# A change to a kernel

A Trainium2 kernel in raw Bass. Each change is traced through the code before it is run; then its result is given, and at the end why.

## The inputs

From the reference program:

~~~python
D_MODEL = 2048
BATCH = 1
SEQ = 256
DEPTH = 1
CHUNK = 128
A_GROUPS = 8
A_WIDTH = 1024
A_GROUP_DIM = A_WIDTH // A_GROUPS
B_HEADS = 8
B_HEAD_DIM = 128
B_WIDTH = B_HEADS * B_HEAD_DIM
Q_BLOCK = 128
N_EXPERTS = 32
TOP_K = 4
D_EXPERT = 512
SWIGLU_LIMIT = 7.0
SWIGLU_ALPHA = 1.702
DEEPNORM_ALPHA = (2.0 * DEPTH) ** 0.25
DEEPNORM_BETA = (8.0 * DEPTH) ** -0.25
LN_EPS = 1e-5
NEG_INF = -1e30
IN_SPLITS = (A_WIDTH, 2 * A_WIDTH, 2 * A_WIDTH + B_WIDTH, 2 * A_WIDTH + 2 * B_WIDTH,
             2 * A_WIDTH + 3 * B_WIDTH, 2 * A_WIDTH + 3 * B_WIDTH + B_HEADS,
             2 * A_WIDTH + 3 * B_WIDTH + B_HEADS + D_MODEL)
IN_COLS = 2 * A_WIDTH + 3 * B_WIDTH + B_HEADS + 2 * D_MODEL
kernel_name = "hybrid_sgu_fox_moe_deepnorm_adaln"
_drawn_inputs = setup_inputs
def setup_inputs(seed: int = 0) -> dict:
    key = jax.random.key(seed)
    ks = jax.random.split(key, 24)
    L, D, E, F = DEPTH, D_MODEL, N_EXPERTS, D_EXPERT
    def nrm(k, shape, scale):
        return jax.random.normal(k, shape, jnp.float32) * scale
    tril = jnp.tril(jnp.ones((CHUNK, CHUNK), jnp.float32))
    return {
        "x": nrm(ks[0], (BATCH, SEQ, D), 1.0),
        "c": nrm(ks[1], (BATCH, D), 1.0),
        "w_ada": nrm(ks[2], (L, D, 6 * D), 0.1 * D ** -0.5),
        "b_ada": nrm(ks[3], (L, 6 * D), 0.02),
        "w_in": nrm(ks[4], (L, D, IN_COLS), D ** -0.5),
        "b_f": 2.0 + nrm(ks[5], (L, B_HEADS), 0.5),
        "sgu_ln_g": 1.0 + nrm(ks[6], (L, A_GROUPS, A_GROUP_DIM), 0.02),
        "spatial_w": tril * nrm(ks[7], (L, A_GROUPS, CHUNK, CHUNK), CHUNK ** -0.5),
        "spatial_b": 1.0 + nrm(ks[8], (L, A_GROUPS, CHUNK), 0.02),
        "w_proj_a": nrm(ks[9], (L, A_WIDTH, D), A_WIDTH ** -0.5),
        "w_proj_b": nrm(ks[10], (L, B_WIDTH, D), B_WIDTH ** -0.5),
        "w_o": nrm(ks[11], (L, D, D), DEEPNORM_BETA * D ** -0.5),
        "ln1_g": 1.0 + nrm(ks[12], (L, D), 0.02),
        "ln1_b": nrm(ks[13], (L, D), 0.02),
        "router_w": nrm(ks[14], (L, D, E), D ** -0.5),
        "router_b": nrm(ks[15], (L, E), 0.01),
        "w_gate": nrm(ks[16], (L, E, D, F), D ** -0.5),
        "b_gate": nrm(ks[17], (L, E, F), 0.02),
        "w_up": nrm(ks[18], (L, E, D, F), D ** -0.5),
        "b_up": nrm(ks[19], (L, E, F), 0.02),
        "w_down": nrm(ks[20], (L, E, F, D), DEEPNORM_BETA * F ** -0.5),
        "b_down": nrm(ks[21], (L, E, D), 0.02),
        "ln2_g": 1.0 + nrm(ks[22], (L, D), 0.02),
        "ln2_b": nrm(ks[23], (L, D), 0.02),
    }
def setup_inputs(seed=0):
    import zlib
    import numpy as np
    out = dict(_drawn_inputs(seed))
    spreads = {}
    factors = {'sgu_ln_g': 5.105,
     'spatial_b': 7.315,
     'router_b': 2.717,
     'b_gate': 8.0,
     'b_up': 8.0,
     'b_down': 6.401,
     'ln2_g': 2.831,
     'ln2_b': 2.879}
    for name, (base, spread) in spreads.items():
        noise = np.random.default_rng([zlib.crc32(name.encode()), seed]).standard_normal(out[name].shape)
        drawn = base * np.exp(spread * noise) if base else spread * noise
        out[name] = __import__('jax').numpy.asarray(drawn.astype(out[name].dtype))
    for name, factor in factors.items():
        out[name] = (out[name] * factor).astype(out[name].dtype)
    return out
~~~

## The kernel

This version passes the check below. Parts that the changes do not touch are left out, as marked.

~~~python
from contextlib import ExitStack
import concourse.bass as bass
from concourse import mybir
F32 = mybir.dt.float32
F32R = mybir.dt.float32r
I32 = mybir.dt.int32
U32 = mybir.dt.uint32
ALU = mybir.AluOpType
ACT = mybir.ActivationFunctionType
AX = mybir.AxisListType
P = 128
D = 2048
SEQ = 256
TB = SEQ // P
KD = D // P
AW = 1024
HEADS = 8
E = 32
# ... lines 19 to 27 left out
COLS = 512
# ... lines 29 to 32 left out
GA = 10
GG = 8
F_COL = GA * COLS
RAW_SLOTS = 6
EXP_SLOTS = 8
# ... lines 38 to 41 left out
KPU = 4
PAIRS = E // 2
KB = 1024
U_, V_, Q_, K_, VB_ = 0, AW, 2 * AW, 3 * AW, 4 * AW
NADA1 = 2 * KD
NPROJ = D // COLS
def layer(nc, A, mod_dram, x1_dram, out):
    ctx = ExitStack()
    with ctx:
        def sem(name):
            return ctx.enter_context(nc.semaphore(name))
# ... lines 53 to 56 left out
        def place(name, shape, dt=F32, at=None):
            size = 4
            for n in shape[1:]:
                size *= n
            size = (size + 31) // 32 * 32
            if at is None:
                at = cursor[0]
                cursor[0] += size
            assert at + size <= room, (name, at + size, room)
            return nc.alloc_sbuf_tensor_at(name, shape, dt, offset=base + at)
        raw = [place(f"raw{s}", [P, KPU, COLS]) for s in range(RAW_SLOTS)]
        x = place("x", [P, TB, D])
# ... lines 69 to 92 left out
        hT = place("hT", [P, KD, SEQ])
        zA = place("zA", [P, TB, F_COL])
        zG = place("zG", [P, TB, GG * COLS])
        acc = place("acc", [P, 4, D])
        tmp = place("tmp", [P, 2, 1536])
        condT = place("condT", [P, KD])
        bada2 = place("bada2", [64, P])
        modrow = place("modrow", [64, P])
# ... lines 101 to 112 left out
        o_hT = phase
        o_zA = o_hT + 16 * KB
        o_zG = o_zA + 40 * KB
        o_acc = o_zG + 32 * KB
        o_tmp = o_acc + 32 * KB
        o_end = o_tmp + 12 * KB
        acc1 = place("acc1", [P, 2, D], at=o_zG)
        mask3 = place("mask3", [P, 3, P])
        cumT = place("cumT", [HEADS, SEQ])
        probs = tmp[:, 1, :].rearrange("p (h c) -> p h c", h=4)
        probsT = tmp[:, 0, :].rearrange("p (h c) -> p h c", h=4)
        wsT = tmp[:, 0, 0:HEADS * P].rearrange("p (g t) -> p g t", g=HEADS)
        lng = tmp[:, 1, 0:AW]
        ws_raw = place("ws_raw", [P, HEADS, P], at=o_acc)
        c_rows = place("c_rows", [KD, P], at=o_acc + 4 * KB)
        bada_rows = place("bada_rows", [2 * KD, P], at=o_acc + 5 * KB)
# ... lines 129 to 134 stand in the diff
        h2T = place("h2T", [P, KD, SEQ], at=o_zG + 16 * KB)
        rw = place("rw", [P, KD, E], at=o_tmp)
        bdown = place("bdown", [E, D], at=o_hT + 112 * KB)
        logit = place("logit", [P, TB, E], at=o_tmp + 2 * KB)
        mask = place("mask", [P, TB, E], at=o_tmp + 2 * KB + 256)
# ... lines 140 to 145 left out
        combT = place("combT", [E, SEQ], at=o_hT + 136 * KB)
        N96 = OVER * E
        o_over = o_hT + 16 * KB
        pc96 = place("pc96", [P, 2 * TB, N96], at=o_over)
        mask96 = place("mask96", [P, TB, N96], at=o_over + 2 * KB)
        pc96T = place("pc96T", [N96, 2 * SEQ], at=o_over + 3 * KB)
# ... lines 152 to 156 left out
        out_acc = place("out_acc", [P, TB, D], at=o_hT + 16 * KB)
        hi = [place(f"hi{s}", [P, KPU, COLS], F32R, at=o_hT + (32 + 8 * s) * KB) for s in range(HI_SLOTS)]
        lo = [place(f"lo{s}", [P, KPU, COLS], F32R, at=o_hT + o * KB) for s, o in enumerate((0, 8, 64, 72))]
        raw += [place(f"raw{6 + s}", [P, KPU, COLS], at=o_hT + o * KB) for s, o in enumerate((104, 80))]
        y = place("y", [P, D], at=o_hT + 112 * KB)
        hsel = place("hsel", [P, KD, P], F32R, at=o_hT + 120 * KB)
        gu_sb = place("gu_sb", [P, 2, FE], at=o_hT + 128 * KB)
        gate_up_T = gu_sb[:, 0, :]
        act = place("act", [P, FC * SLOTS], at=o_hT + 132 * KB)
        sel = place("sel", [P, TB, P], at=o_hT + 133 * KB)
        selw = place("selw", [P, TB, P], at=o_hT + 134 * KB)
        selwT = place("selwT", [P, SEQ], at=o_hT + 135 * KB)
        pair = place("pair", [P, KD, P], at=RAW_SLOTS * 8 * KB)
        x1_back = place("x1_back", [P, D], at=o_hT + 56 * KB)
        g2_row, ln2g, ln2b = [place(f"row_{n}", [P, D], at=o_hT + (32 + 8 * i) * KB) for i, n in enumerate(["g2", "ln2g", "ln2b"])]
        bank = ctx.enter_context(nc.psum_tensor("bank", [P, 8, COLS], F32))
# ... lines 173 to 175 left out
        landed = [sem(f"landed{s}") for s in range(EXP_SLOTS)]
# ... lines 177 to 196 left out
        ada2_done = sem("ada2_done")
# ... lines 198 to 200 left out
        main_used = sem("main_used")
# ... lines 202 to 217 left out
        scores_done = sem("scores_done")
        max_done = sem("max_done")
        exp_done = sem("exp_done")
        probs_done = sem("probs_done")
        pT_done = sem("pT_done")
# ... lines 223 to 228 stand in the diff
        cols2_copied = sem("cols2_copied")
        modT_done = sem("modT_done")
        modrow_done = sem("modrow_done")
        mod_stored = sem("mod_stored")
        merged_done = sem("merged_done")
        mT_done = sem("mT_done")
        mT_copied = sem("mT_copied")
        row_in = {n: sem(f"in_{n}") for n in ("g1", "ln1g", "ln1b", "sc2", "sh2", "rw", "rb", "bdown", "g2", "ln2g", "ln2b")}
# ... lines 237 to 296 left out
        def win_unit(g, u, gates=False):
            col = g * COLS + (HEADS if gates else 0)
            return A["w_in"][0, u * COLS:(u + 1) * COLS, bass.ds(col, COLS)].rearrange("(k p) f -> p k f", p=P)
        def square_unit(w, n, u):
            return w[0, u * COLS:(u + 1) * COLS, n * COLS:(n + 1) * COLS].rearrange("(k p) f -> p k f", p=P)
        def gu_unit(e, i):
            w = A["w_gate"] if i % 2 == 0 else A["w_up"]
            r = (i // 2) * KPU * P
            return w[0, e, r:r + KPU * P, :].rearrange("(k p) f -> p k f", p=P)
        def down_unit(e, c):
            return A["w_down"][0, e, c * P:(c + 1) * P, :].rearrange("p (n f) -> p n f", n=KPU)
        def flat(slot):
            return slot[:, :, :].rearrange("p k f -> p (k f)")
        MAIN_FILLS = NADA1 // RAW_SLOTS
        ADA_FILLS = NADA1 // RAW_SLOTS + 1
# ... lines 312 to 319 left out
        EXP_FILLS = [ADA_FILLS + 2 * KD] * 2 + [MAIN_FILLS + GA + GG + 2 * NPROJ] * 4 + [0] * 2
        GM = GA + GG
        block = ctx.enter_context(nc.Block())
        @block.sync
        def _(sp):
            def ada1_load(i, m):
                sp.dma_start(flat(raw[m]), ada_unit(3 * i + m // 2, m % 2)).then_inc(landed[m], 16)
            for m in range(RAW_SLOTS):
                ada1_load(0, m)
            with sp.Fori(1, NADA1 // RAW_SLOTS) as i:
                for m in range(RAW_SLOTS):
                    sp.wait_ge(ada1_done, i * RAW_SLOTS + m - 5)
                    ada1_load(i, m)
            for m in range(2):
                sp.wait_ge(ada1_done, NADA1 - 2 + m - 5)
                ada1_load(NADA1 // RAW_SLOTS, m)
            def mixer_loads(g, gates, ada):
                first = isinstance(g, int) and g == 0
                for u in range(4):
                    if first:
                        sp.wait_ge(ada1_done, NADA1 - RAW_SLOTS + u + 1)
                    else:
                        sp.wait_ge(main_used, 4 * g + u - 3)
                    sp.dma_start(raw[2 + u][:, :, :], win_unit(g, u, gates)).then_inc(landed[2 + u], 16)
                    if ada:
                        j = u
                        if first and j < 2:
                            sp.wait_ge(ada1_done, NADA1 - 1 + j)
                        else:
                            sp.wait_ge(ada2_done, 4 * g + j - 1)
                        sp.dma_start(flat(raw[j % 2]), ada_unit(g, 2 + j)).then_inc(landed[j % 2], 16)
            mixer_loads(0, False, True)
            with sp.Fori(1, GA) as g:
                mixer_loads(g, False, True)
            for g in range(GA, GM):
                mixer_loads(g, True, g < KD)
            for n in range(NPROJ):
                for u in range(4):
                    sp.wait_ge(main_used, 4 * (GM + n) + u - 3)
                    w = A["w_proj_a"] if u < 2 else A["w_proj_b"]
                    sp.dma_start(raw[2 + u][:, :, :], square_unit(w, n, u % 2)).then_inc(landed[2 + u], 16)
            for n in range(NPROJ):
                for u in range(4):
                    sp.wait_ge(main_used, 4 * (GM + NPROJ + n) + u - 3)
# ... lines 364 to 375 stand in the diff
            for i in range(GU // 2):
                sp.wait_ge(lo_ready, i + 1)
                task_load(i, gu_unit(1, i))
            def expert_of(X):
                return sp.value_load(task_i[0:1, bass.ds(X, 1)], min_val=0, max_val=E - 1)
            def await_slot(X, j):
                if j in DOWN_BEHIND:
                    sp.wait_ge(down_used, X * FC + (DOWN_BEHIND[j] + 1))
                else:
                    sp.wait_ge(lo_ready, X * GU + LO_BEHIND[j])
            def turn_loads(X, m, plan):
                experts = {k: expert_of(X + k) for k in sorted({k for k, _ in plan.values()})}
                for j, (k, i) in plan.items():
                    await_slot(X, j)
                    if (k == -1 and i == 0) or (k == 1 and i < 2):
                        sp.sem_inc(loads_begun, 1)
                    task_load((TURN * (m + 1) + j) % EXP_SLOTS, down_unit(experts[k], i) if k == -1 else gu_unit(experts[k], i))
            sp.wait_ge(tables_done, 1)
            turns = sp.value_load(turns_i[0:1, 0:1], min_val=PAIRS - 1, max_val=PAIRS - 1 + EXTRA // 2)
            with sp.Fori(0, turns) as q:
# ... lines 396 to 400 left out
            for c, j in enumerate(TAIL_DOWN):
                await_slot(last, j)
                if c == 0:
                    sp.sem_inc(loads_begun, 1)
                task_load((TURN + j) % EXP_SLOTS, down_unit(e, c))
            sp.wait_ge(unit_used, last * GU + GU)
            for name, dst, src in [("g2", g2_row, mod_dram[3 * KD:4 * KD, :].rearrange("k c -> (k c)")),
                                   ("ln2g", ln2g, A["ln2_g"][0, :]), ("ln2b", ln2b, A["ln2_b"][0, :])]:
                sp.dma_start(dst[:, :], src.partition_broadcast(P)).then_inc(row_in[name], 16)
            sp.wait_ge(x1_stored, 16)
            sp.dma_start(x1_back[:, :], x1_dram[:, :]).then_inc(x1_loaded, 16)
            for tb in range(TB):
                sp.wait_ge(out_ready, tb + 1)
                sp.dma_start(out[0, tb * P:(tb + 1) * P, :], out_acc[:, tb, :]).then_inc(out_stored, 16)
            sp.wait_ge(out_stored, 16 * TB)
        @block.gpsimd
        def _(pool):
            steps = [0]
            def chain(ins):
                steps[0] += 1
                ins.then_inc(pool_step, 1)
                pool.wait_ge(pool_step, steps[0])
# ... lines 423 to 440 left out
            for b in range(OVER):
                rows = slice(b * E, (b + 1) * E)
# ... lines 443 to 454 left out
            pool.wait_ge(modrow_done, 1)
            pool.dma_start(mod_dram[:, :], modrow[:, :]).then_inc(mod_stored, 16)
            pool.wait_ge(mod_stored, 16)
            pool.wait_ge(main_used, 4 * (GM + NPROJ))
            for name, dst, src in [("g1", g1_row, mod_dram[0:KD, :].rearrange("k c -> (k c)")),
# ... lines 460 to 463 left out
                if name == "ln1b":
                    pool.wait_ge(mT_done, 2 * NPROJ)
                pool.dma_start(dst[:, :], src.partition_broadcast(P)).then_inc(row_in[name], 16)
            pool.dma_start(rw[:, :, :], A["router_w"][0].rearrange("(k p) e -> p k e", p=P)).then_inc(row_in["rw"], 16)
            pool.dma_start(rb_row[:, :], A["router_b"][0:1, :]).then_inc(row_in["rb"], 16)
            pool.dma_start(bdown[:, :], A["b_down"][0]).then_inc(row_in["bdown"], 16)
# ... lines 470 to 473 left out
            for n in range(4):
                pool.memset(y[:, n * COLS:(n + 1) * COLS], 0.0).then_inc(y_filled, 1)
        @block.tensor
        def _(pe):
# ... lines 478 to 507 left out
            def main_unit(G, u):
                pe.wait_ge(landed[2 + u], (G + MAIN_FILLS + 1) * 16)
            def group(G, lhsT, banks):
                for u in range(4):
                    main_unit(G, u)
                    if isinstance(G, int) and G == 0:
                        pe.wait_ge(h_done, 4 * (u + 1))
                    for tb in range(TB):
                        for kk in range(KPU):
                            last = pe.matmul(bank[:, banks[tb], :], lhsT[:, u * KPU + kk, tb * P:(tb + 1) * P],
                                             raw[2 + u][:, kk, :], start=(u == 0 and kk == 0),
                                             stop=(u == 3 and kk == KPU - 1))
                    last.then_inc(main_used, 1)
            def win_group(G, parity):
                if not (isinstance(G, int) and G < 2):
                    pe.wait_ge(z_copied, G * 2 - 2)
                group(G, hT, [2 * parity, 2 * parity + 1])
# ... lines 525 to 531 left out
            for tb in range(TB):
                for k in range(KD):
                    pe.matmul(bank[:, 4, tb * HEADS:(tb + 1) * HEADS], hT[:, k, tb * P:(tb + 1) * P], wf[:, k, :],
# ... lines 535 to 537 left out
            def qkT(half):
                for h in range(4 * half, 4 * half + 4):
# ... lines 540 to 546 left out
                    for i, off in enumerate((Q_, Q_, K_, K_)):
                        last = T(bank[:, b, i * P:(i + 1) * P], zA[:, i % 2, off + h * P:off + (h + 1) * P])
                    last.then_inc(qkT_done, 1)
            def sgu():
# ... lines 551 to 553 left out
                for g in range(HEADS):
                    pe.matmul(bank[:, 4 + g // 2, (g % 2) * SEQ:(g % 2 + 1) * SEQ], wsT[:, g, :],
                              zA[:, 0:TB, V_ + g * P:V_ + (g + 1) * P], start=True, stop=True).then_inc(sgu_done, 1)
            def cumulate():
# ... lines 558 to 561 left out
                pe.matmul(bank[:, 4, HEADS:2 * HEADS], ones[:, :], l0, start=True, stop=False)
                pe.matmul(bank[:, 4, HEADS:2 * HEADS], tri_incl[:, :], l1, start=False, stop=True)
                pe.matmul(bank[0:HEADS, 5, 0:P], l0, tri_incl[:, :], start=True, stop=True)
                pe.matmul(bank[0:HEADS, 5, P:SEQ], l0, ones[:, :], start=True, stop=False)
                pe.matmul(bank[0:HEADS, 5, P:SEQ], l1, tri_incl[:, :], start=False, stop=True).then_inc(cum_done, 1)
            def scores(half):
# ... lines 568 to 573 stand in the diff
                        o = bank[:, 4 + hh, tb * P:tb * P + (tb + 1) * P]
                        pe.matmul(o, zA[:, tb, Q_ + h * P:Q_ + (h + 1) * P], zA[:, 0:tb + 1, K_ + h * P:K_ + (h + 1) * P],
                                  start=True, stop=False)
                        last = pe.matmul(o, ident[0:HEADS, h:h + 1].to_broadcast([HEADS, P]), cumT[:, 0:(tb + 1) * P],
                                         start=False, stop=True)
                    last.then_inc(scores_done, 1)
            def probsT_of(half):
                for hh in range(4):
                    pe.wait_ge(probs_done, 4 * half + hh + 1)
# ... lines 583 to 585 left out
            def oT(half):
                for hh in range(4):
                    h = 4 * half + hh
                    pe.wait_ge(pT_copied, h + 1)
                    pe.matmul(bank[:, 4 + hh, 0:SEQ], zA[:, 0, VB_ + h * P:VB_ + (h + 1) * P], probsT[:, hh, 0:SEQ],
                              start=True, stop=False)
                    pe.matmul(bank[:, 4 + hh, P:SEQ], zA[:, 1, VB_ + h * P:VB_ + (h + 1) * P], probsT[:, hh, SEQ:3 * P],
                              start=False, stop=True).then_inc(oT_done, 1)
            def yaT():
                pe.wait_ge(z_copied, 2 * GM)
                for b in range(4):
                    for i in range(4):
                        tb, c = i // 2, 2 * b + i % 2
                        last = T(bank[:, b, i * P:(i + 1) * P], zA[:, tb, U_ + c * P:U_ + (c + 1) * P])
                    last.then_inc(yaT_done, 1)
            after = {10: [lambda: qkT(0)], 11: [lambda: qkT(1)], 12: [sgu], 13: [cumulate], 14: [lambda: scores(0)],
                     15: [lambda: probsT_of(0)], 16: [lambda: oT(0), lambda: scores(1)],
                     17: [lambda: probsT_of(1), yaT, lambda: oT(1)]}
            for G in range(GA, GM):
                win_group(G, G % 2)
# ... lines 606 to 633 stand in the diff
                pe.wait_ge(merged_done, 2 * (n + 1))
                for b in range(2):
                    for i in range(4):
                        k, tb = 2 * b + i // 2, i % 2
                        last = T(bank[:, s + b, i * P:(i + 1) * P], zG[:, tb, n * COLS + k * P:n * COLS + (k + 1) * P])
                    last.then_inc(mT_done, 1)
            for n in range(NPROJ):
                project(n)
                if n == 0:
                    pe.wait_ge(cols2_copied, 1)
                    T(bank[0:4 * KD, 6, 0:P], modcol[:, :]).then_inc(modT_done, 1)
                if n:
                    mergedT(n - 1)
            mergedT(NPROJ - 1)
# ... lines 648 to 656 stand in the diff
                for b in range(4):
                    for i in range(4):
                        k = 4 * b + i
                        last = T(bank[:, 4 * tb + b, i * P:(i + 1) * P], h2[:, tb, k * P:(k + 1) * P])
                    last.then_inc(h2T_done, 1)
            for tb in range(TB):
                pe.wait_ge(h2T_copied, 4 * (tb + 1))
                if tb == 0:
                    pe.wait_ge(row_in["rw"], 16)
                    pe.wait_ge(row_in["rb"], 16)
# ... lines 667 to 689 left out
            def gather(g, pieces):
                for b in pieces:
# ... lines 692 to 695 left out
                    for c in range(4 * b, 4 * b + 4):
                        for tb in range(TB):
                            last = pe.matmul(bank[:, 6 + b % 2, (c % 4) * P:(c % 4 + 1) * P], h2[:, tb, c * P:(c + 1) * P],
# ... lines 699 to 708 left out
            def gate_and_up(X, i):
# ... lines 710 to 714 left out
                for kk in range(KPU):
                    for part in (hi[i % HI_SLOTS], lo[i % LO_SLOTS]):
                        last = pe.matmul(bank[:, i % 2, :], hsel[:, (i // 2) * KPU + kk, :], part[:, kk, :],
                                         start=(i < 2 and kk == 0 and part is hi[i % HI_SLOTS]),
                                         stop=(i >= GU - 2 and kk == KPU - 1 and part is lo[i % LO_SLOTS]))
# ... lines 720 to 726 left out
            def scatter(q, pieces):
                for i in pieces:
# ... lines 729 to 731 left out
                    pe.matmul(bank[:, 7 if i % 2 == 0 else 6, :], selwT[:, tb * P:(tb + 1) * P],
                              y[:, n * COLS:(n + 1) * COLS], start=True, stop=True).then_inc(scattered, 1)
# ... lines 734 to 738 left out
            def down(X, q, off, c):
# ... lines 740 to 743 left out
                pe.wait_ge(landed[s], (q * 3 + (off // EXP_SLOTS + EXP_FILLS[s] + 1)) * 16)
# ... lines 745 to 790 left out
            pe.wait_ge(row_in["bdown"], 16)
            for i in range(GU):
# ... lines 793 to 796 left out
                pe.matmul(bank[:, 4 + i % 2, :], combT[:, tb * P:(tb + 1) * P],
                          bdown[:, n * COLS:(n + 1) * COLS], start=True, stop=True).then_inc(bias_done, 1)
# ... lines 799 to 819 left out
        def _(act_):
            def copy(dst, src, **k):
                return act_.activation(dst, src, ACT.Copy, **k)
            act_.dma_start(c_rows[:, :], A["c"][0, :].rearrange("(k p) -> k p", p=P)).then_inc(c_loaded, 16)
            for dst, src in ((bada_rows[:, :], A["b_ada"][0, 0:2 * D].rearrange("(k p) -> k p", p=P)),
# ... lines 825 to 829 left out
                             (bada2[:, :], A["b_ada"][0, 2 * D:6 * D].rearrange("(k p) -> k p", p=P))):
# ... lines 831 to 833 left out
            act_.dma_start(wf[:, :, :], A["w_in"][0, :, F_COL:F_COL + HEADS].rearrange("(k p) f -> p k f", p=P)).then_inc(wf_loaded, 16)
            act_.wait_ge(cT_done, 1)
            copy(cT[:, 0, :], bank[:, 0, 0:KD]).then_inc(sig_c, 1)
            act_.activation(cT[:, 1, :], bank[:, 0, 0:KD], ACT.Sigmoid).then_inc(sig_c, 1)
            act_.wait_ge(rowsT_done, 1)
            copy(wsT[:, 0:4, :], bank[:, 2, :]).then_inc(rowsT_copied, 1)
            copy(wsT[:, 4:8, :], bank[:, 3, :]).then_inc(rowsT_copied, 1)
            copy(badaT[:, :], bank[:, 1, 0:2 * KD])
            copy(bsT[:, :], bank[:, 1, 32:32 + HEADS])
            copy(bgu[:, :, 0:FC], bank[:, 1, P:2 * P].rearrange("p (e c) -> p e c", e=E))
            copy(bgu[:, :, FC:2 * FC], bank[:, 1, 2 * P:3 * P].rearrange("p (e c) -> p e c", e=E)).then_inc(rowsT_copied, 1)
            for b in range(8):
                act_.wait_ge(xT_done, b + 1)
                copy(hT[:, 2 * b:2 * b + 2, :], bank[:, (4 + b) % 8, :]).then_inc(xT_copied, 1)
            def z_out(G, parity, dst, func):
                act_.wait_ge(main_used, G * 4 + 4)
                for tb in range(TB):
                    act_.activation(dst(tb), bank[:, 2 * parity + tb, :], func).then_inc(z_copied, 1)
            def zA_cols(G):
                return lambda tb: zA[:, tb, bass.ds(G * COLS, COLS)]
            with act_.Fori(0, 2) as i:
                for parity in range(2):
                    G = i * 2 + parity
# ... lines 857 to 861 left out
            with act_.Fori(3, 5) as i:
                for parity in range(2):
                    G = i * 2 + parity
# ... lines 865 to 871 left out
            def gate_out(G):
                z_out(G, G % 2, lambda tb: zG[:, tb, (G - GA) * COLS:(G - GA + 1) * COLS], ACT.Sigmoid)
            def qkT_out(half):
                for h in range(4 * half, 4 * half + 4):
                    act_.wait_ge(qkT_done, h + 1)
                    copy(zA[:, 0:TB, Q_ + h * P:Q_ + (h + 1) * P], bank[:, 4 + h % 4, 0:SEQ].rearrange("p (t c) -> p t c", t=TB),
                         scale=SCALE).then_inc(qkT_copied, 1)
                    copy(zA[:, 0:TB, K_ + h * P:K_ + (h + 1) * P], bank[:, 4 + h % 4, SEQ:2 * SEQ].rearrange("p (t c) -> p t c", t=TB)
                         ).then_inc(qkT_copied, 1)
            def cum_out():
                act_.wait_ge(cum_done, 1)
                copy(cum[:, :], bank[:, 4, 0:2 * HEADS]).then_inc(cum_copied, 1)
                copy(cumT[:, :], bank[0:HEADS, 5, 0:SEQ], scale=-1.0).then_inc(cum_copied, 1)
            def exps(half):
                act_.wait_ge(max_done, half + 1)
# ... lines 887 to 890 left out
                                    accum_out=sums[:, 2 * hh + 1:2 * hh + 2]).then_inc(exp_done, 1)
            def pT_out(half):
                for hh in range(4):
                    act_.wait_ge(pT_done, 4 * half + hh + 1)
                    copy(probsT[:, hh, :], bank[:, 4 + hh, 0:3 * P]).then_inc(pT_copied, 1)
# ... lines 896 to 908 stand in the diff
            qkT_out(1)
            gate_out(12)
            gate_out(13)
            cum_out()
            gate_out(14)
# ... lines 914 to 917 left out
            oT_out(0)
            exps(1)
            gate_out(17)
            pT_out(1)
            yaT_out()
# ... lines 923 to 932 stand in the diff
            for tb in range(TB):
                for b in range(4):
                    act_.wait_ge(h2T_done, 4 * tb + b + 1)
                    copy(h2T[:, 4 * b:4 * b + 4, tb * P:(tb + 1) * P],
                         bank[:, 4 * tb + b, :].rearrange("p (k c) -> p k c", k=4)).then_inc(h2T_copied, 1)
            def hi_part(X, i, off, q=0):
                s = off % EXP_SLOTS
                act_.wait_ge(landed[s], (q * 3 + (off // EXP_SLOTS + EXP_FILLS[s] + 1)) * 16)
                if not (isinstance(X, int) and X == 0 and i < HI_SLOTS):
                    act_.wait_ge(unit_used, X * GU + (i + 1 - HI_SLOTS))
                copy(hi[i % HI_SLOTS][:, :, :], raw[s][:, :, :]).then_inc(hi_ready, 1)
# ... lines 944 to 951 left out
            copy(combT[:, :], bank[0:E, 2, 0:SEQ]).then_inc(combT_copied, 1)
            def pair_out(g, pieces=range(4)):
                for b in pieces:
                    act_.wait_ge(gathered, g * 4 + (b + 1))
                    copy(pair[:, 4 * b:4 * b + 4, :], bank[:, 6 + b % 2, :]).then_inc(pair_copied, 1)
            def tokens_hi(g, half):
                act_.wait_ge(pair_copied, g * 4 + 4)
                for b in range(2):
                    copy(hsel[:, 8 * b:8 * b + 8, 0:SLOTS], pair[:, 8 * b:8 * b + 8, half * SLOTS:(half + 1) * SLOTS]
                         ).then_inc(hsel_hi, 1)
            def rows_of(X, i):
                act_.wait_ge(unit_used, X * GU + (GU - 1 + i))
                copy(gu_sb[:, i, :], bank[:, i, :]).then_inc(gu_copied, 1)
# ... lines 965 to 967 left out
            def weights_out(q):
                act_.wait_ge(selwT_done, q + 1)
                copy(selwT[:, :], bank[:, 7, 0:SEQ]).then_inc(selwT_filled, 1)
            def rows_down(X, half):
                act_.wait_ge(down_used, X * FC + FC)
                for n in range(4):
                    copy(y[half * SLOTS:(half + 1) * SLOTS, n * COLS:(n + 1) * COLS],
# ... lines 975 to 1033 left out
        def _(dve):
            steps = [0]
            def chain(ins):
                steps[0] += 1
                ins.then_inc(dve_step, 1)
                dve.wait_ge(dve_step, steps[0])
# ... lines 1040 to 1042 left out
            def add_unit(dst, slot, k, done):
                return dve.scalar_tensor_tensor(out=dst, in0=flat(slot), scalar=condT[:, k], in1=dst,
                                                op0=ALU.mult, op1=ALU.add).then_inc(done, 1)
            def ada1(i, m):
# ... lines 1047 to 1049 left out
                dve.wait_ge(landed[m], (i + 1) * 16)
# ... lines 1051 to 1060 left out
            dve.tensor_tensor(mod1[:, 0:KD], bank[:, 0, 0:KD], badaT[:, 0:KD], ALU.add).then_inc(mod1_done, 1)
            dve.scalar_tensor_tensor(out=mod1[:, KD:2 * KD], in0=bank[:, 0, KD:2 * KD], scalar=1.0, in1=badaT[:, KD:2 * KD],
                                     op0=ALU.add, op1=ALU.add).then_inc(mod1_done, 1)
            dve.wait_ge(mod1_done, 2)
            dve.wait_ge(xT_copied, 8)
            for k in range(KD):
                dve.tensor_scalar(hT[:, k, :], hT[:, k, :], mod1[:, KD + k:KD + k + 1], mod1[:, k:k + 1],
                                  ALU.mult, ALU.add).then_inc(h_done, 1)
            def ada2(k):
                for j in range(4):
                    if not (isinstance(k, int) and k == 0):
                        dve.wait_ge(ada2_done, k * 4 + j - 3)
                    dve.wait_ge(landed[j % 2], (k * 2 + j // 2 + ADA_FILLS + 1) * 16)
# ... lines 1074 to 1079 left out
            for tb in range(TB):
                for g in range(HEADS):
                    dve.bn_stats(st[:, tb * HEADS + g, :], zA[:, tb, V_ + g * P:V_ + (g + 1) * P]).then_inc(v_stat, 1)
# ... lines 1083 to 1086 left out
            dve.tensor_scalar(mv[:, :, 1], mv[:, :, 1], EPS, None, ALU.add).then_inc(v_var, 1)
# ... lines 1088 to 1091 left out
            for tb in range(TB):
                for g in range(HEADS):
                    v = zA[:, tb, V_ + g * P:V_ + (g + 1) * P]
                    i = tb * HEADS + g
                    ins = dve.tensor_scalar(v, v, mv[:, i, 0:1], rstd[:, i:i + 1], ALU.subtract, ALU.mult)
                ins.then_inc(vn_done, 1)
            for tb in range(TB):
# ... lines 1099 to 1101 left out
                v = zA[:, tb, V_:V_ + AW]
# ... lines 1103 to 1107 left out
            dve.tensor_tensor(lf[:, :], lf[:, :], lt[:, :], ALU.subtract).then_inc(lf_done, 2)
            def gate_u():
                for g in range(HEADS):
                    dve.wait_ge(sgu_done, g + 1 if g % 2 else g + 2)
                    u = zA[:, 0:TB, U_ + g * P:U_ + (g + 1) * P]
                    dve.scalar_tensor_tensor(out=u, in0=bank[:, 4 + g // 2, (g % 2) * SEQ:(g % 2 + 1) * SEQ].rearrange("p (t c) -> p t c", t=TB),
                                             scalar=bsT[:, g:g + 1], in1=u, op0=ALU.add, op1=ALU.mult).then_inc(ya_done, 1)
            def maxima(half):
                if half:
                    dve.wait_ge(pT_done, 4)
                for hh in range(4):
                    h = 4 * half + hh
                    dve.wait_ge(scores_done, h + 1)
                    dve.scalar_tensor_tensor(out=probs[:, hh, 0:P], in0=bank[:, 4 + hh, 0:P], scalar=cum[:, h:h + 1],
                                             in1=mask3[:, 0, :], op0=ALU.add, op1=ALU.add).then_inc(scored, 1)
                    dve.scalar_tensor_tensor(out=probs[:, hh, P:3 * P], in0=bank[:, 4 + hh, P:3 * P], scalar=cum[:, HEADS + h:HEADS + h + 1],
                                             in1=mask3[:, 1:3, :].rearrange("p b c -> p (b c)"), op0=ALU.add, op1=ALU.add).then_inc(scored, 1)
                for hh in range(4):
                    dve.wait_ge(scored, 8 * half + 2 * hh + 2)
                    dve.tensor_reduce(mx[:, 0, 2 * hh:2 * hh + 1], probs[:, hh, 0:P], AX.X, ALU.max).then_inc(scored_max, 1)
                    dve.tensor_reduce(mx[:, 0, 2 * hh + 1:2 * hh + 2], probs[:, hh, P:3 * P], AX.X, ALU.max).then_inc(scored_max, 1)
                dve.wait_ge(scored_max, 8 * half + 8)
                dve.tensor_scalar(mx[:, 1, :], mx[:, 0, :], -1.0, None, ALU.mult).then_inc(max_done, 1)
            def normalise(half):
                dve.wait_ge(exp_done, 8 * (half + 1))
# ... lines 1133 to 1138 left out
            ada2(11)
            ada2(12)
            gate_u()
            ada2(13)
            ada2(14)
            dve.wait_ge(cum_copied, 2)
# ... lines 1145 to 1155 stand in the diff
                    gb = zG[:, tb, D + n * COLS:D + (n + 1) * COLS]
                    dve.tensor_tensor(ga, bank[:, 4 * (n % 2) + tb, :], ga, ALU.mult).then_inc(gated, 1)
                    dve.tensor_tensor(gb, bank[:, 4 * (n % 2) + 2 + tb, :], gb, ALU.mult).then_inc(gated, 1)
                for tb in range(TB):
                    ga = zG[:, tb, n * COLS:(n + 1) * COLS]
# ... lines 1161 to 1169 stand in the diff
                    chain(dve.scalar_tensor_tensor(out=t, in0=g1_row[:, cols], scalar=1.0, in1=bank[:, 2 * (n % 2) + tb, :],
                                                   op0=ALU.add, op1=ALU.mult))
                    dve.scalar_tensor_tensor(out=x[:, tb, cols], in0=x[:, tb, cols], scalar=ALPHA, in1=t,
                                             op0=ALU.mult, op1=ALU.add).then_inc(res_done, 1)
# ... lines 1174 to 1183 stand in the diff
                    for tb in range(TB):
                        dve.wait_ge(res_done, 2 * n + tb + 1)
                        chain(dve.bn_stats(st[:, 4 * tb + n, :], x[:, tb, cols]))
            def norm_stats(t, tb, var, pieces=range(4)):
                for i in pieces:
                    ins = dve.bn_stats(st[:, 4 * tb + i, :], t[:, tb, i * COLS:(i + 1) * COLS])
                chain(ins)
                chain(dve.bn_aggr(mv[:, tb, :], st[:, 4 * tb:4 * tb + 4, :].rearrange("p a b -> p (a b)")))
                dve.tensor_scalar(mv[:, tb, 1:2], mv[:, tb, 1:2], EPS, None, ALU.add).then_inc(var, 1)
            def normalise_rows(t, tb, std):
# ... lines 1194 to 1196 left out
                chain(dve.tensor_scalar(row, row, mv[:, tb, 0:1], rstd[:, tb:tb + 1], ALU.subtract, ALU.mult))
            def gain_and_shift(dst, row, gain, shift):
                chain(dve.tensor_tensor(dst, row, gain[:, :], ALU.mult))
                return dve.tensor_tensor(dst, dst, shift[:, :], ALU.add)
            dve.wait_ge(res_done, 2 * NPROJ)
            for tb in range(TB):
                norm_stats(x, tb, var1, [NPROJ - 1])
            for tb in range(TB):
                normalise_rows(x, tb, std1)
                gain_and_shift(h2[:, tb, :], x[:, tb, :], sc2_row, sh2_row).then_inc(h2_done, 1)
            for tb in range(TB):
# ... lines 1208 to 1216 left out
                for i in range(TOPK):
# ... lines 1218 to 1221 left out
                    else:
                        chain(dve.tensor_scalar(onehot[:, :], *hot, None, ALU.is_equal))
                        chain(dve.tensor_tensor(mask[:, tb, :], mask[:, tb, :], onehot[:, :], ALU.add))
                        chain(dve.scalar_tensor_tensor(out=comb[:, tb, 0:E], in0=onehot[:, :], scalar=topw[:, tb, i:i + 1],
                                                       in1=comb[:, tb, 0:E], op0=ALU.mult, op1=ALU.add))
# ... lines 1227 to 1234 left out
            def lo_part(X, i, off):
                dve.wait_ge(hi_ready, X * GU + (i + 1))
                dve.tensor_tensor(lo[i % LO_SLOTS][:, :, :], raw[off % EXP_SLOTS][:, :, :], hi[i % HI_SLOTS][:, :, :].bitcast(F32),
                                  ALU.subtract).then_inc(lo_ready, 1)
# ... lines 1239 to 1268 left out
            gain_and_shift(x[:, 0, :], x[:, 0, :], ln1g, ln1b).then_inc(x1_done, 1)
            lo_part(0, 1, 1)
            lo_part(0, 2, 2)
            gain_and_shift(x[:, 1, :], x[:, 1, :], ln1g, ln1b).then_inc(x1_done, 1)
# ... lines 1273 to 1284 left out
            def tokens_lo(X, half):
                for b in range(2):
                    dve.wait_ge(hsel_hi, X * 2 + (b + 1))
                    dve.tensor_tensor(hsel[:, 8 * b:8 * b + 8, SLOTS:P], pair[:, 8 * b:8 * b + 8, half * SLOTS:(half + 1) * SLOTS],
                                      hsel[:, 8 * b:8 * b + 8, 0:SLOTS].bitcast(F32), ALU.subtract).then_inc(hsel_lo, 1)
            def add_back(q, pieces=range(8)):
                for i in pieces:
# ... lines 1292 to 1294 left out
                    dve.tensor_tensor(o, o, bank[:, 7 if i % 2 == 0 else 6, :], ALU.add).then_inc(scatter_added, 1)
            def activate(X, e):
# ... lines 1297 to 1299 left out
                dve.tensor_tensor(gate_up_T.rearrange("p (c s) -> p c s", s=SLOTS),
                                  bank[:, 6, :].rearrange("p (c s) -> p c s", s=SLOTS), bias, ALU.add).then_inc(biased, 1)
# ... lines 1302 to 1306 left out
                dve.scalar_tensor_tensor(out=u, in0=u, scalar=1.0, in1=g, op0=ALU.add, op1=ALU.mult).then_inc(gate_up, 1)
# ... lines 1308 to 1342 left out
            for i in range(GU):
# ... lines 1344 to 1346 left out
                dve.tensor_copy(out_acc[:, tb, n * COLS:(n + 1) * COLS], bank[:, 4 + i % 2, :]).then_inc(bias_copied, 1)
# ... lines 1348 to 1363 left out
            for name in ("g2", "ln2g", "ln2b"):
                dve.wait_ge(row_in[name], 16)
# ... lines 1366 to 1394 left out
~~~

## The check

Each version is built for the chip and then run in the instruction-level simulator with its race detector on. The run must end, and the outputs must be finite and agree with the reference within bounds. A version can fail by a data race, a semaphore race, a deadlock, NaN or inf, wrong values, a read of memory that it has not written, or a refusal by the build. The simulator fills memory that was never written with NaN and refuses most reads of bytes that still belong to an earlier tile.

## Change 1, to the kernel above

~~~diff
--- before.py
+++ after.py
@@ -129,6 +129,11 @@
         bs_rows = place("bs_rows", [HEADS, P], at=o_acc + 6 * KB)
         bg_rows = place("bg_rows", [P, P], at=o_acc + 7 * KB)
         bu_rows = place("bu_rows", [P, P], at=o_acc + 8 * KB)
+        zAr = place("zAr", [P, TB, F_COL], F32R, at=o_zA)
+        mT_hi = place("mT_hi", [P, KD, SEQ], F32R, at=o_hT)
+        mT_lo = place("mT_lo", [P, KD, SEQ], F32R, at=o_acc)
+        w_hi = [place(f"w_hi{s}", [P, KPU, COLS], F32R, at=8 * s * KB) for s in range(2)]
+        w_lo = [place(f"w_lo{s}", [P, KPU, COLS], F32R, at=o_acc + o * KB) for s, o in enumerate((16, 36))]
         g1_row, ln1g, sc2_row, sh2_row, ln1b = [
             place(f"row_{n}", [P, D], at=o_zA + i * 8 * KB) for n, i in (("g1", 0), ("ln1g", 1), ("sc2", 2), ("sh2", 3), ("ln1b", 5))]
         h2 = place("h2", [P, TB, D], at=o_acc)
@@ -223,6 +228,11 @@
         pT_copied = sem("pT_copied")
         oT_done = sem("oT_done")
         oT_copied = sem("oT_copied")
+        oT_lo = sem("oT_lo")
+        yaT_lo = sem("yaT_lo")
+        w_hi_ready = sem("w_hi_ready")
+        w_lo_ready = sem("w_lo_ready")
+        mT_lo_done = sem("mT_lo_done")
         yaT_done = sem("yaT_done")
         yaT_copied = sem("yaT_copied")
         cols2_done = sem("cols2_done")
@@ -364,12 +374,8 @@
                     sp.dma_start(raw[2 + u][:, :, :], square_unit(A["w_o"], n, u)).then_inc(landed[2 + u], 16)
             def task_load(s, src):
                 sp.dma_start(raw[s][:, :, :], src).then_inc(landed[s], 16)
-            sp.wait_ge(ada2_done, 4 * KD)
+            sp.wait_ge(main_used, 4 * (GM + 2 * NPROJ))
             for i in range(GU):
-                if 2 <= i < RAW_SLOTS:
-                    sp.wait_ge(main_used, 4 * (GM + 2 * NPROJ) - RAW_SLOTS + i + 1)
-                if i == RAW_SLOTS:
-                    sp.wait_ge(cols2_done, 1)
                 if i == RAW_SLOTS + 1:
                     sp.wait_ge(logit_done, TB)
                 task_load(i, gu_unit(0, i))
@@ -568,6 +574,7 @@
                 pe.wait_ge(cum_copied, 2)
                 if half:
                     pe.wait_ge(oT_copied, 4)
+                    pe.wait_ge(oT_lo, 4)
                 for hh in range(4):
                     h = 4 * half + hh
                     for tb in range(TB):
@@ -606,28 +613,39 @@
                 for stage in after[G]:
                     stage()
             pe.wait_ge(oT_copied, 8)
+            pe.wait_ge(oT_lo, 8)
             pe.wait_ge(ada2_done, 4 * KD)
             for j in range(4):
                 for k in range(KD):
                     last = pe.matmul(bank[:, 7, j * KD + k:j * KD + k + 1], acc[:, j, k * P:(k + 1) * P], ones[:, 0:1],
                                      start=True, stop=True)
             last.then_inc(cols2_done, 1)
+            def split_unit(n, u):
+                pe.wait_ge(w_hi_ready, n + 1)
+                pe.wait_ge(w_lo_ready, n + 1)
+            def three_products(o, n, kk, a_hi, a_lo, start, stop):
+                pe.matmul(o, a_hi, w_hi[n % 2][:, kk, :], start=start, stop=False)
+                pe.matmul(o, a_hi, w_lo[n % 2][:, kk, :], start=False, stop=False)
+                return pe.matmul(o, a_lo, w_hi[n % 2][:, kk, :], start=False, stop=stop)
             def project(n):
                 s = 4 * (n % 2)
                 if n == 0:
                     pe.wait_ge(yaT_copied, 4)
+                    pe.wait_ge(yaT_lo, 4)
                 if n == 1:
                     pe.wait_ge(modrow_done, 1)
                 if n >= 2:
                     pe.wait_ge(mT_copied, 2 * (n - 1))
+                    pe.wait_ge(mT_lo_done, 2 * (n - 1))
                 for u in range(4):
-                    main_unit(GM + n, u)
-                    off = V_ if u < 2 else Q_
+                    split_unit(4 * n + u, u)
+                    off, off_lo = (V_, U_) if u < 2 else (Q_, K_)
                     for tb in range(TB):
                         for kk in range(KPU):
                             c = (u % 2) * KPU + kk
-                            last = pe.matmul(bank[:, s + 2 * (u // 2) + tb, :], zA[:, tb, off + c * P:off + (c + 1) * P],
-                                             raw[2 + u][:, kk, :], start=(c == 0), stop=(c == 7))
+                            last = three_products(bank[:, s + 2 * (u // 2) + tb, :], 4 * n + u, kk,
+                                                  zAr[:, tb, off + c * P:off + (c + 1) * P],
+                                                  zAr[:, tb, off_lo + c * P:off_lo + (c + 1) * P], c == 0, c == 7)
                     last.then_inc(main_used, 1)
             def mergedT(n):
                 s = 4 * (n % 2)
@@ -648,9 +666,18 @@
             for n in range(NPROJ):
                 if n == 0:
                     pe.wait_ge(mT_copied, 2 * NPROJ)
+                    pe.wait_ge(mT_lo_done, 2 * NPROJ)
                 if n >= 2:
                     pe.wait_ge(res_done, 2 * (n - 1))
-                group(GM + NPROJ + n, hT, [2 * (n % 2), 2 * (n % 2) + 1])
+                for u in range(4):
+                    split_unit(4 * (NPROJ + n) + u, u)
+                    for tb in range(TB):
+                        for kk in range(KPU):
+                            k = u * KPU + kk
+                            last = three_products(bank[:, 2 * (n % 2) + tb, :], 4 * (NPROJ + n) + u, kk,
+                                                  mT_hi[:, k, tb * P:(tb + 1) * P], mT_lo[:, k, tb * P:(tb + 1) * P],
+                                                  k == 0, k == KD - 1)
+                    last.then_inc(main_used, 1)
             pe.wait_ge(res_done, 2 * NPROJ)
             for tb in range(TB):
                 pe.wait_ge(h2_done, tb + 1)
@@ -896,13 +923,20 @@
             def oT_out(half):
                 for h in range(4 * half, 4 * half + 4):
                     act_.wait_ge(oT_done, h + 1)
-                    copy(zA[:, 0:TB, Q_ + h * P:Q_ + (h + 1) * P],
+                    copy(zAr[:, 0:TB, Q_ + h * P:Q_ + (h + 1) * P],
                          bank[:, 4 + h % 4, 0:SEQ].rearrange("p (t c) -> p t c", t=TB)).then_inc(oT_copied, 1)
             def yaT_out():
                 for b in range(4):
                     act_.wait_ge(yaT_done, b + 1)
-                    copy(zA[:, 0:TB, V_ + 2 * b * P:V_ + 2 * (b + 1) * P],
+                    copy(zAr[:, 0:TB, V_ + 2 * b * P:V_ + 2 * (b + 1) * P],
                          bank[:, b, :].rearrange("p (t c) -> p t c", t=TB)).then_inc(yaT_copied, 1)
+            def w_hi_part(n):
+                act_.wait_ge(landed[2 + n % 4], (GM + n // 4 + MAIN_FILLS + 1) * 16)
+                if n == 0:
+                    act_.wait_ge(ada2_done, 4 * KD)
+                if n >= 2:
+                    act_.wait_ge(main_used, 4 * GM + n - 1)
+                copy(w_hi[n % 2][:, :, :], raw[2 + n % 4][:, :, :]).then_inc(w_hi_ready, 1)
             gate_out(10)
             qkT_out(0)
             gate_out(11)
@@ -923,10 +957,20 @@
             oT_out(1)
             act_.wait_ge(cols2_done, 1)
             copy(modcol[:, :], bank[:, 7, 0:4 * KD]).then_inc(cols2_copied, 1)
-            for n in range(NPROJ):
+            def mT_out(n):
                 for b in range(2):
                     act_.wait_ge(mT_done, 2 * n + b + 1)
-                    copy(hT[:, 4 * n + 2 * b:4 * n + 2 * b + 2, :], bank[:, 4 * (n % 2) + b, :]).then_inc(mT_copied, 1)
+                    copy(mT_hi[:, 4 * n + 2 * b:4 * n + 2 * b + 2, :], bank[:, 4 * (n % 2) + b, :]).then_inc(mT_copied, 1)
+            for i in range(2):
+                w_hi_part(i)
+            for n in range(NPROJ):
+                for i in range(4 * n + 2, 4 * n + 6):
+                    w_hi_part(i)
+                if n:
+                    mT_out(n - 1)
+            mT_out(NPROJ - 1)
+            for i in range(4 * NPROJ + 2, 8 * NPROJ):
+                w_hi_part(i)
             for tb in range(TB):
                 act_.wait_ge(var1, tb + 1)
                 act_.activation(rstd[:, tb:tb + 1], mv[:, tb, 1:2], ACT.Sqrt).then_inc(std1, 1)
@@ -1145,11 +1189,40 @@
             maxima(0)
             ada2(15)
             normalise(0)
+            def oT_lo_part(half):
+                for h in range(4 * half, 4 * half + 4):
+                    dve.wait_ge(oT_copied, h + 1)
+                    dve.tensor_tensor(zAr[:, 0:TB, K_ + h * P:K_ + (h + 1) * P],
+                                      bank[:, 4 + h % 4, 0:SEQ].rearrange("p (t c) -> p t c", t=TB),
+                                      zAr[:, 0:TB, Q_ + h * P:Q_ + (h + 1) * P].bitcast(F32), ALU.subtract).then_inc(oT_lo, 1)
+            def w_lo_part(n):
+                dve.wait_ge(w_hi_ready, n + 1)
+                dve.tensor_tensor(w_lo[n % 2][:, :, :], raw[2 + n % 4][:, :, :], w_hi[n % 2][:, :, :].bitcast(F32),
+                                  ALU.subtract).then_inc(w_lo_ready, 1)
+            oT_lo_part(0)
             maxima(1)
             normalise(1)
-            dve.wait_ge(modT_done, 1)
-            dve.tensor_tensor(modrow[:, :], bank[0:4 * KD, 6, 0:P], bada2[:, :], ALU.add).then_inc(modrow_done, 1)
+            for b in range(4):
+                dve.wait_ge(yaT_copied, b + 1)
+                dve.tensor_tensor(zAr[:, 0:TB, U_ + 2 * b * P:U_ + 2 * (b + 1) * P],
+                                  bank[:, b, :].rearrange("p (t c) -> p t c", t=TB),
+                                  zAr[:, 0:TB, V_ + 2 * b * P:V_ + 2 * (b + 1) * P].bitcast(F32), ALU.subtract).then_inc(yaT_lo, 1)
+            oT_lo_part(1)
+            dve.wait_ge(cols2_done, 1)
+            for i in range(2):
+                w_lo_part(i)
+            def mT_lo_part(n):
+                for b in range(2):
+                    dve.wait_ge(mT_copied, 2 * n + b + 1)
+                    rows = slice(4 * n + 2 * b, 4 * n + 2 * b + 2)
+                    dve.tensor_tensor(mT_lo[:, rows, :], bank[:, 4 * (n % 2) + b, :].rearrange("p (k c) -> p k c", k=2),
+                                      mT_hi[:, rows, :].bitcast(F32), ALU.subtract).then_inc(mT_lo_done, 1)
             for n in range(NPROJ):
+                for i in range(4 * n + 2, 4 * n + 6):
+                    w_lo_part(i)
+                if n == 0:
+                    dve.wait_ge(modT_done, 1)
+                    dve.tensor_tensor(modrow[:, :], bank[0:4 * KD, 6, 0:P], bada2[:, :], ALU.add).then_inc(modrow_done, 1)
                 dve.wait_ge(main_used, 4 * (GM + n + 1))
                 for tb in range(TB):
                     ga = zG[:, tb, n * COLS:(n + 1) * COLS]
@@ -1161,9 +1234,15 @@
                     gb = zG[:, tb, D + n * COLS:D + (n + 1) * COLS]
                     dve.wait_ge(gated, 4 * n + 2 * tb + 2)
                     dve.tensor_tensor(ga, ga, gb, ALU.add).then_inc(merged_done, 1)
-            dve.wait_ge(row_in["g1"], 16)
+                if n:
+                    mT_lo_part(n - 1)
+            mT_lo_part(NPROJ - 1)
             for n in range(NPROJ):
+                for i in range(4 * (NPROJ + n) + 2, min(4 * (NPROJ + n) + 6, 8 * NPROJ)):
+                    w_lo_part(i)
                 dve.wait_ge(main_used, 4 * (GM + NPROJ + n + 1))
+                if n == 0:
+                    dve.wait_ge(row_in["g1"], 16)
                 for tb in range(TB):
                     t = zG[:, tb, D + n * COLS:D + (n + 1) * COLS]
                     cols = slice(n * COLS, (n + 1) * COLS)
@@ -1174,10 +1253,10 @@
                 if n == 0:
                     for name in ("ln1g", "sc2", "sh2", "ln1b"):
                         dve.wait_ge(row_in[name], 16)
-                    dve.wait_ge(cols2_done, 1)
-                    chain(dve.scalar_tensor_tensor(out=h2[:, 0, :], in0=sc2_row[:, :], scalar=1.0, in1=ln1b[:, :],
+                    t = zG[:, 0, D:2 * D]
+                    chain(dve.scalar_tensor_tensor(out=t, in0=sc2_row[:, :], scalar=1.0, in1=ln1b[:, :],
                                                    op0=ALU.add, op1=ALU.mult))
-                    chain(dve.tensor_tensor(sh2_row[:, :], sh2_row[:, :], h2[:, 0, :], ALU.add))
+                    chain(dve.tensor_tensor(sh2_row[:, :], sh2_row[:, :], t, ALU.add))
                     chain(dve.scalar_tensor_tensor(out=sc2_row[:, :], in0=sc2_row[:, :], scalar=1.0, in1=ln1g[:, :],
                                                    op0=ALU.add, op1=ALU.mult))
                 if n < NPROJ - 1:
~~~

### Trace

1. The hunks, in order.
   - Placements: `zAr` over `o_zA`, `mT_hi` at `o_hT`, `mT_lo` at `o_acc`, `w_hi` at byte 0 and 8 KB, `w_lo` at `o_acc` +16 and +36 KB.
   - Five new semaphores.
   - SP: one `main_used` wait replaces the `ada2_done`, per-slot and `cols2_done` waits before the expert loads.
   - PE: `scores` and the pre-cols2 point wait on `oT_lo`. `project` and the w_o loop use three F32R products per chunk.
   - ACT: `oT_out`, `yaT_out` and `mT_out` write F32R; `w_hi_part` is new.
   - DVE: low parts of oT, yaT, the weights and mT; `modrow` moves; the `g1` wait moves; the scratch moves from `h2[:,0,:]` to `zG[:,0,D:2*D]`.

2. Addresses, in KB from `o_hT`: hT 0–16, zA 16–56, zG 56–88, acc 88–120, tmp 120–132. `mT_hi` is 16·256·4 = 16 KB at 0–16, exactly hT. `mT_lo` is 88–104 (acc 0 and 1). `w_lo[0]` is 104–112 (acc 2). `w_lo[1]` is 124–132, tmp from 4 KB on, ending with tmp. `w_hi` covers raw[0] and raw[1], the first things placed. Nothing advances the cursor, so space does not grow.

3. Do `w_hi` and `w_lo` overwrite live data? `w_hi_part(0)` waits `ada2_done` at 4*KD, so raw[0] and raw[1] have been read for the last time. DVE waits `cols2_done` before `w_lo_part(0)`; the cols2 matmuls read acc. They stand on PE after oT(1), the last reader of probsT, and the Trainium skill's TensorE page says matmuls complete in program order. So acc and tmp are free. `rw` takes tmp 0–2 KB and `logit` and `mask` start at 2 KB, below 4 KB. The placements in lines 140–145 are left out.

4. The attention parts. `oT_out(0)` writes Q heads 0–3; `oT_lo_part(0)` writes K heads 0–3 after `oT_copied`. Can scores(0) still read K? oT(0) depends on the probabilities made from scores(0), so no. scores(1) reads K heads 4–7, which are disjoint, and reuses banks 4–7 after both `oT_copied` 4 and `oT_lo` 4. ACT reading bank 4+h%4 for h+1 beside DVE on the bank for h uses different banks, which satisfies the PSUM page's collision rule.

5. yaT: bank b holds U chunks 2b and 2b+1 transposed, ordered (tb, c). ACT puts the high part in V, and DVE the low part in U after `yaT_copied` b+1, which follows `yaT_done` b+1, so that part of U has been read. project(0) waits `yaT_copied` 4 and `yaT_lo` 4 before writing banks 0–3. Shapes are [P,2,256] on all sides. `(V_, U_)` and `(Q_, K_)` match high and low.

6. Operands: each subtraction has at most one PSUM input, and its SBUF high part is read as a bitcast to F32. Matmul operands are all F32R on both sides, and each was written under its F32R name by ACT or DVE, the pattern of `hi`, `lo` and `hsel`.

7. Weight ring, first trips. w_hi(0) and (1) need only landed[2], landed[3] and `ada2_done`. w_hi(2) overwrites slot 0 after `main_used` 4GM+1, meaning unit 0 was used. w_lo(2) waits `w_hi_ready` 3, so it too follows that use. SP refills raw[2+u] after `main_used` 4(GM+n)+u−3; at n=1, u=0 that is 4GM+1, after unit 0. Unit 0's products waited `w_lo_ready` 1, so DVE had finished with the raw bytes. PE no longer waits `landed`, but ACT does and DVE follows ACT.

8. Can the ring stop? ACT and DVE at n=0 take parts 2–5; part 5 needs 4GM+4, all of project(0). DVE then waits `modT_done`, which PE issues after project(0) once `cols2_copied` is set, and sets `modrow_done`, which project(1) needs. PE needs nothing from ACT or DVE that stands behind this.
   At n=1, parts 6–9 need at most 4GM+8, project(1), whose last unit is part 7. PE then runs mergedT(0) after `merged_done` 2, which DVE gave at n=0. ACT does `mT_out(0)`, DVE `mT_lo_part(0)`, and project(2) gets its 2 and 2.
   At n=3, part 17 needs 4GM+16, all of project(3); parts 16 and 17 are the first w_o units, which SP loads after 4GM+13 and 4GM+14. mT parts 2 and 3 follow. No cycle.

9. w_o: DVE n=0 takes 18–21, the last needing 4GM+20, which is group 0. Group 0 needs `mT_copied` 8 and `mT_lo_done` 8, both already issued. Groups 2 and 3 wait `res_done` 2 and 4, set in DVE's trips 0 and 1. Trip 3 takes only 30 and 31 through the `min`. ACT's last range is 18–31. Both sides reach 32 parts.

10. PSUM through merging: mergedT(n) writes banks 4(n%2) and +1 after `merged_done`, so the gating reads are over. project(n+2) waits for both high and low reads. w_o group 0 takes banks 0 and 1 after `mT_lo_done` 8; group 1 takes 2 and 3, last read by gating at n=2. Each bank's chain has one start (c==0 or k==0, first product) and one stop (third product). Bank 6 for modT was read by oT's low part before `oT_lo` 8, and `modrow` reads it before project(1).

11. Does the scratch move harm anything? `zG[:,0,D:2*D]` lies at 64–72. `ln1b` is at 56–64 and disjoint. The gate values there are dead after the merges. Trip 0's tb=0 residual reads `zG[:,0,D:D+512]` shortly before the scratch write; the chained tb=1 op stands between them on DVE's FIFO, and its completion is awaited first. The chained scratch ops are done before n=1 writes t. The old scratch sat in `mT_lo`, still read by w_o; that use is gone.

12. SP's removed waits: `main_used` 4(GM+8) is the end of w_o, which follows `ada2_done` and cols2. raw[6] at 104–112 is `w_lo[0]`, raw[0] and raw[1] are `w_hi`; all were last read by w_o. raw[7] at 80–88 covers h2T and keeps `logit_done`. No w_o unit needs these loads, so the later start blocks nothing.

13. Row loads: `g1` enters zA after `main_used` 4(GM+4), when project has read all of `zAr`. h2 over `mT_lo` is written after `res_done` 8, which follows all products. Dropping low×low leaves a relative term near the square of the rounding, small for the bounds.

14. Forecast: no fault is found. The riskiest new access is ACT's overwrite of the two-deep `w_hi`, with DVE's `w_lo` behind it; `act_.wait_ge(main_used, 4 * GM + n - 1)` closes it. Remaining doubt lies in the unseen small placements in tmp and in the F32R accuracy before the router. A pass is expected.

Verdict before the run: it passes the check (chance of passing: 83 in 100).

### Result

The version passed the check.

## Why change 1 passed

A near version deadlocked:

~~~text
DeadlockException: Deadlock detected!
simulate(): machine quiescent with 53 timeline(s) still parked — deadlock:
  core 0 I-1901: parked on SemWait { wait: SyncWait { sync_type: semaphore, id: 163, ant_name: Some("w_lo_ready"), wait_mode: sem_ge_imm, wait_value: Some(3), wait_reg: None }, receive_overhead_ns: 29 }
  core 0 I-1918: parked on Devic
~~~

From that version to this one:

~~~diff
--- before.py
+++ after.py
@@ -1212,6 +1212,4 @@
             for i in range(2):
                 w_lo_part(i)
-            dve.wait_ge(modT_done, 1)
-            dve.tensor_tensor(modrow[:, :], bank[0:4 * KD, 6, 0:P], bada2[:, :], ALU.add).then_inc(modrow_done, 1)
             def mT_lo_part(n):
                 for b in range(2):
@@ -1223,4 +1221,7 @@
                 for i in range(4 * n + 2, 4 * n + 6):
                     w_lo_part(i)
+                if n == 0:
+                    dve.wait_ge(modT_done, 1)
+                    dve.tensor_tensor(modrow[:, :], bank[0:4 * KD, 6, 0:P], bada2[:, :], ALU.add).then_inc(modrow_done, 1)
                 dve.wait_ge(main_used, 4 * (GM + n + 1))
                 for tb in range(TB):
~~~

The order of DVE's queue was the easiest thing to break. `project(0)` calls `split_unit` for units 0 to 3, so its third unit waits `w_lo_ready` at 3. PE issues the transpose that sets `modT_done` only after `project(0)`. In the passing version the `n == 0` trip first runs `w_lo_part(i)` for parts 2 to 5, and only then reaches `dve.wait_ge(modT_done, 1)`. Parts 2 and 3 complete `project(0)`; part 5 needs `main_used` at 4·GM+4, its end. PE then sets `modT_done`, DVE writes `modrow`, and `project(1)` passes its `modrow_done` wait.

The near version had that wait straight after parts 0 and 1. DVE had then given two increments of `w_lo_ready` and stood before the third, while PE could not reach the transpose without it. The message shows I-1901 parked on `w_lo_ready` with wait value 3, which is the printed `pe.wait_ge(w_lo_ready, n + 1)` at n = 2. The second parked wait is cut off; DVE on `modT_done` is likely among the rest.

The deciding rule comes from the code: a wait on one engine's stream must not stand ahead of work that the signalling engine needs first. On a chip the near version would likely hang (not run).

The trace in hindsight. The forecast was right. Step 8 decided it: it places DVE's wait on `modT_done` after parts 2 to 5 and finds that PE needs nothing standing behind it, which is exactly what the near version broke. Recounted, part 5 needs 4·GM+4, part 9 needs 4·GM+8 and part 17 needs 4·GM+16, as written. Step 14 names the overwrite of `w_hi` as the riskiest access; its closing line holds. Steps 3 and 14 leave open the placements in the omitted lines, and step 13 judges the accuracy of the three products without a figure; the pass settles both for the simulator, not for the chip.

To carry over. When a multi-engine pipeline of split weights gains a prologue, count how many increments the producer has issued before each of its unrelated waits, and compare that with what the engine behind the awaited signal needs to get there.
